# A change to a kernel

A Trainium2 kernel in raw Bass. Each change is traced through the code before it is run; then its result is given, and at the end why.

## The inputs

From the reference program:

~~~python
D_MODEL = 1024
BATCH = 1
SEQ = 1024
DEPTH = 1
RET_HEADS = 4
RET_HEAD_DIM = D_MODEL // 2 // RET_HEADS
RET_WIDTH = RET_HEADS * RET_HEAD_DIM
RET_CHUNK = 128
DN_HEADS = 4
DN_HEAD_DIM = D_MODEL // 2 // DN_HEADS
DN_WIDTH = DN_HEADS * DN_HEAD_DIM
DN_CHUNK = 64
CONV_WIDTH = 4
ROPE_THETA = 10000.0
N_GROUPS = 4
EXPERTS_PER_GROUP = 8
N_EXPERTS = N_GROUPS * EXPERTS_PER_GROUP
TOP_K = 2
D_EXPERT = D_MODEL // 2
N_MOD = 6
NORM_EPS = 1e-6
IN_COLS = 4 * RET_WIDTH + 4 * DN_WIDTH + 2 * DN_HEADS
GRID_W = 64
NA_HEAD_DIM = 64
NA_WIDTH = D_MODEL // 2
NA_HEADS = NA_WIDTH // NA_HEAD_DIM
NA_KH = 8
NA_KW = 16
GLA_HEADS = 4
GLA_VAL_WIDTH = D_MODEL - NA_WIDTH
GLA_DV = GLA_VAL_WIDTH // GLA_HEADS
GLA_DK = GLA_DV // 2
GLA_KEY_WIDTH = GLA_HEADS * GLA_DK
GLA_GATE_RANK = 16
GLA_GATE_NORM = 16.0
GLA_CHUNK = 64
D_MIX = NA_WIDTH + GLA_VAL_WIDTH
D_FF = 4 * D_MODEL
D_IN = sum(IN_SPLITS)
EPS = 1e-6
_drawn_inputs = setup_inputs
def setup_inputs(seed=0):
    out = dict(first_inputs(seed))
    for name, value in second_inputs(seed + 1).items():
        if name != "x":
            out[name + "_2"] = value
    return out
def setup_inputs(seed=0):
    import zlib
    import numpy as np
    out = dict(_drawn_inputs(seed))
    spreads = {}
    factors = {'dn_norm_w': 3.976,
     'norm2_w': 2.831,
     'b_group': 3.707,
     'b_expert': 5.624,
     'final_norm_w': 4.217,
     'ln_mix_g_2': 3.141,
     'na_rpb_2': 143.125,
     'gla_gate_bias_fwd_2': 4.309,
     'gla_gate_bias_bwd_2': 4.503,
     'gla_norm_g_2': 20.675,
     'ln_ff_g_2': 10.845,
     'ln_final_g_2': 21.625}
    for name, (base, spread) in spreads.items():
        noise = np.random.default_rng([zlib.crc32(name.encode()), seed]).standard_normal(out[name].shape)
        drawn = base * np.exp(spread * noise) if base else spread * noise
        out[name] = __import__('jax').numpy.asarray(drawn.astype(out[name].dtype))
    for name, factor in factors.items():
        out[name] = (out[name] * factor).astype(out[name].dtype)
    return out
~~~

## The kernel

This version passes the check below. Parts that the changes do not touch are left out, as marked.

~~~python
from contextlib import ExitStack, contextmanager
import numpy as np
import concourse.bass as bass
from concourse import mybir
F32 = mybir.dt.float32
I32 = mybir.dt.int32
U32 = mybir.dt.uint32
ALU = mybir.AluOpType
ACT = mybir.ActivationFunctionType
AX = mybir.AxisListType
ds = bass.ds
P = 128
T = 1024
D = 1024
NT = T // P
NK = D // P
BANK = 512
NEG = -1.0e30
EPS = 1e-6
RH = 4
DH = 128
RC = 128
DC = 64
GROUPS, PER_GROUP = 4, 8
NE = GROUPS * PER_GROUP
DE = D // 2
BLOCKS = 2 * T // P + NE
ROWS, W = 16, 64
KH, KW = 8, 16
NAH, NAD = 8, 64
DK, DV = 64, 128
DFF = 4 * D
NF = DFF // P
IN1 = 8 * 512 + 8
IN2 = 3 * 512 + 2 * 256 + 2 * 512 + 32
LEVELS = (1, 2, 4, 8, 16, 32)
def shape_constants():
# ... lines 38 to 47 left out
    c["chunk"] = same
    c["before"] = j < i[None, :]
    for b in LEVELS:
        c[f"level{b}"] = (i[None, :] // (2 * b) == j // (2 * b)) & (i[None, :] % (2 * b) >= b) & (j % (2 * b) < b)
# ... lines 52 to 58 left out
    c["token"] = j + P * np.arange(NT)[None, :]
    c["steps"] = np.repeat(P * np.arange(NT)[None, :], P, 0)
    c["inv_freq"] = np.repeat((np.float32(10000.0) ** (-np.arange(0, DH, 2, dtype=np.float32) / np.float32(DH)))[None, :], P, 0)
    q = i % W
# ... lines 63 to 67 left out
class Line:
    def __init__(self, k, name, step=1, credit=0, engine=None):
        self.k, self.step, self.count, self.engine = k, step, credit, engine
        self.sem = k.ctx.enter_context(k.nc.semaphore(name))
        self.name = name
        k.lines.append(self)
    def __call__(self, instruction):
        instruction.then_inc(self.sem, self.step)
        self.count += self.step
        loop = self.k.loop
        assert loop is None or self in loop.per, f"{self.name} is not among the loop's lines"
        return Mark(self, self.count, loop)
class Mark:
    def __init__(self, line, at, loop, ago=0):
        self.line, self.at, self.loop, self.ago = line, at, loop, ago
    def before(self, rounds):
        return Mark(self.line, self.at, self.loop, self.ago + rounds)
    def order(self):
        back = self.ago * self.loop.per[self.line] * self.line.step if self.loop else 0
        return (self.at - back) if self.loop is None or not self.loop.over else self.value()
    def value(self):
        if self.loop is None:
            return self.at
        per = self.loop.per[self.line] * self.line.step
        if self.loop.over:
            return self.at + (self.loop.n - 1) * per
        return self.loop.i * per + (self.at - self.ago * per)
class Rounds:
    def __init__(self, k, n, per):
        self.k, self.n, self.per, self.over = k, n, dict(per), False
    def __enter__(self):
        assert self.k.loop is None
        self.k.loop = self
        self.base = {line: line.count for line in self.per}
        self.fori = self.k.nc.Fori(0, self.n)
        self.i = self.fori.__enter__()
        return self
    def last(self, line, ago=1):
        return Mark(line, self.base[line] + self.per[line] * line.step, self, ago)
    def step(self, line, nth, ago=1):
        return Mark(line, self.base[line] + nth * line.step, self, ago)
    def __exit__(self, *failed):
        self.fori.__exit__(*failed)
        if failed[0] is None:
            made = {line: (line.count - self.base[line]) // line.step for line in self.per}
            assert made == self.per, "steps a round: " + ", ".join(f"{x.name} {n}" for x, n in made.items())
            for line, per in self.per.items():
                line.count = self.base[line] + self.n * per * line.step
            self.over = True
            self.k.loop = None
class Program:
    CREDIT = 256
    def __init__(self, nc, ctx, io, tap=None):
        self.nc, self.ctx, self.io, self.lines, self.loop, self.areas = nc, ctx, io, [], None, 0
        self.tap = tap
        self.v = Line(self, "vector_steps", credit=self.CREDIT, engine=nc.vector)
        self.a = Line(self, "scalar_steps", credit=self.CREDIT, engine=nc.scalar)
        self.p = Line(self, "tensor_steps", credit=self.CREDIT, engine=nc.tensor)
        self.g = Line(self, "gpsimd_steps", credit=self.CREDIT, engine=nc.gpsimd)
        for line in (self.v, self.a, self.p, self.g):
            line.engine.sem_inc(line.sem, self.CREDIT)
        self.slot = [Line(self, f"load_slot{n}", step=16) for n in range(10)]
        self.soft = [Line(self, f"soft_slot{n}", step=16) for n in range(5)]
        self.store = Line(self, "stores", step=16)
        self.passed = ctx.enter_context(nc.semaphore("waits_passed"))
    def area(self, shape, dtype=F32):
        self.areas += 1
        return self.nc.sbuf_tensor(f"area{self.areas}", list(shape), dtype)
    def wait(self, engine, *marks):
        latest = {}
        for m in marks:
            if m.line not in latest or m.order() > latest[m.line].order():
                latest[m.line] = m
        for m in latest.values():
            engine.wait_ge(m.line.sem, m.value())
    @contextmanager
    def only(self, engine, cond, line, steps):
        before = self.now(line)
        with engine.If(cond):
            yield
        assert line.count == before[0].at + steps * line.step
        with engine.Else():
            self.wait(engine, *before)
            engine.sem_inc(line.sem, steps * line.step)
    def settled(self, engine):
        engine.sem_inc(self.passed, 1)
    def now(self, *lines):
        return [Mark(x, x.count, self.loop) for x in lines]
    def meet(self):
        assert self.loop is None
        for engine in (self.nc.sync, self.nc.vector, self.nc.scalar, self.nc.tensor, self.nc.gpsimd):
            for line in self.lines:
                if line.count:
                    engine.wait_ge(line.sem, line.count)
    def rounds(self, n, **per):
        return Rounds(self, n, {self.named(k): c for k, c in per.items() if c})
    def named(self, k):
        lines = {"v": self.v, "a": self.a, "p": self.p, "g": self.g, "store": self.store}
        lines.update({f"s{n}": x for n, x in enumerate(self.slot)})
        lines.update({f"q{n}": x for n, x in enumerate(self.soft)})
        return lines[k]
    def take(self, line, after, chain):
        own = self.now(line) if chain else [m for m in after if m.line is line]
        self.wait(line.engine, *own, *[m for m in after if m.line is not line])
    def V(self, instruction, *args, after=(), chain=True, **kw):
        self.take(self.v, after, chain)
        return self.v(instruction(*args, **kw))
    def A(self, out, in_, func, after=(), chain=True, **kw):
        self.take(self.a, after, chain)
        return self.a(self.nc.scalar.activation(out, in_, func, **kw))
    def G(self, instruction, *args, after=(), **kw):
        self.take(self.g, after, True)
        return self.g(instruction(*args, **kw))
def wide(ap, axis, n):
    shape = list(ap.shape)
    shape.insert(axis, n)
    return ap.unsqueeze(axis).broadcast_to(shape)
def interleave(*streams):
    streams = list(streams)
    while streams:
        streams = [x for x in streams if next(x, x) is not x]
def spread(dram, n, parts=P):
    return bass.AP(dram.tensor, dram.offset, [[0, parts], [1, n]])
def rstd(k, out, total, n, m, eps=EPS):
    v = k.nc.vector
    m = k.V(v.tensor_scalar, out, total, 1.0 / n, eps, ALU.mult, ALU.add, after=[m])
    m = k.V(v.reciprocal, out, out, after=[m])
    return k.A(out, out, ACT.Sqrt, after=[m])
def norm_transpose(k, x, xT, scale, shift, xn_dram=None):
    nc = k.nc
    with ExitStack() as c:
        sq = c.enter_context(k.area([P, D], F32))
        xn = c.enter_context(k.area([P, D], F32))
        ss = c.enter_context(k.area([P, 2], F32))
        store = 1 if xn_dram is not None else 0
        with k.rounds(NT, a=2 + NK // 2, v=3 + NK // 2, p=2, q4=store) as r:
            i = r.i
            m = k.A(sq[:, :], x[:, ds(i, 1), :].squeeze(1), ACT.Square, accum_out=ss[:, 0:1], after=[r.step(k.v, 2)])
            m = rstd(k, ss[:, 1:2], ss[:, 0:1], D, m)
            before = [r.last(k.p)] + ([r.last(k.soft[4])] if store else [])
            m = k.V(nc.vector.tensor_scalar, xn[:, :], x[:, ds(i, 1), :].squeeze(1), ss[:, 1:2], None, ALU.mult,
                    after=[m] + before)
            if store:
                k.wait(nc.gpsimd, m)
                k.soft[4](nc.gpsimd.dma_start(xn_dram[ds(i * P, P), :], xn[:, :]))
            for half in range(2):
                bank = k.bank[half]
# ... lines 215 to 219 left out
                for q in range(4):
# ... lines 221 to 223 left out
                    if half == 0:
                        k.A(dst, src, ACT.Identity, scale=scale[:, f:f + 1],
                            bias=shift[:, f:f + 1] if shift is not None else 0.0, after=[t])
                    elif shift is not None:
                        k.V(nc.vector.tensor_scalar, dst, src, scale[:, f:f + 1], shift[:, f:f + 1],
                            ALU.mult, ALU.add, after=[t])
                    else:
                        k.V(nc.vector.tensor_scalar, dst, src, scale[:, f:f + 1], None, ALU.mult, after=[t])
    k.meet()
def load_columns(k, slot, wbuf, w, col, n, after=()):
    k.wait(k.nc.sync, *after)
    return k.slot[slot](k.nc.sync.dma_start(wbuf, w[:, ds(col, n)].rearrange("(k p) c -> p k c", p=P)))
def project(k, xT, w, col0, chunks, evacuate, v=0, a=0, g=0):
    nc = k.nc
    with ExitStack() as c:
        wbuf = [c.enter_context(k.area([P, NK, BANK], F32)) for _ in range(2)]
        def chunk(s, at, before, used):
            loaded = load_columns(k, s, wbuf[s][:, :, :], w, at * BANK + col0, BANK, after=used)
            for m in range(NT):
                k.wait(nc.tensor, *before(m))
                if m == 0:
                    k.wait(nc.tensor, loaded)
                for f in range(NK):
                    t = nc.tensor.matmul(k.bank[m][:, :], xT[:, f, m * P:(m + 1) * P], wbuf[s][:, f, :],
                                         start=f == 0, stop=f == NK - 1)
                evacuate(at, m, k.bank[m], k.p(t))
        if chunks % 2 == 0 and chunks > 2:
            with k.rounds(chunks // 2, p=2 * NT, v=2 * v, a=2 * a, g=2 * g, s0=1, s1=1) as r:
                chunk(0, r.i * 2, lambda m: [r.last(k.v), r.last(k.a)], [r.step(k.p, NT)])
                made = k.now(k.v, k.a)
                chunk(1, r.i * 2 + 1, lambda m: made, [r.last(k.p)])
        else:
            for n in range(chunks):
                made = k.now(k.v, k.a)
                chunk(n % 2, n, lambda m: made, k.now(k.p) if n > 1 else [])
    k.meet()
def modulation(k, mod, gates):
    nc, io = k.nc, k.io
    third = 2 * D
    with ExitStack() as c:
# ... lines 264 to 271 left out
        k.wait(nc.vector, bias, silu)
        with k.rounds(NK // 2, v=6, s0=1, s1=1, s2=1, s3=1, s4=1, s5=1) as r:
            for h in range(2):
                for j in range(3):
                    s = 3 * h + j
                    k.wait(nc.sync, r.step(k.v, s + 1))
                    m = k.slot[s](nc.sync.dma_start(wa[s][:, :], io["w_ada"][ds((r.i * 2 + h) * P, P), j * third:(j + 1) * third]))
                    part = acc[:, j * third:(j + 1) * third]
                    k.V(nc.vector.scalar_tensor_tensor, part, wa[s][:, :], cT[:, ds(r.i * 2 + h, 1)], part, ALU.mult, ALU.add,
                        after=[m, r.step(k.v, s - 2, ago=0) if h else r.step(k.v, s + 4)])
        done = k.now(k.v)
        k.wait(nc.tensor, *done)
        for j in range(6 * NK):
            t = nc.tensor.matmul(k.bank[0][:, j:j + 1], acc[:, j * P:(j + 1) * P], k.c("ones")[:, 0:1], start=True, stop=True)
        t = k.p(t)
        k.V(nc.vector.tensor_copy, mod[:, :], k.bank[0][:, 0:6 * NK], after=[t])
        for n, (gate, at) in enumerate(((gates[0], 2), (gates[1], 5))):
            for h in range(2):
                b = 1 + 2 * n + h
                t = k.p(nc.tensor.matmul(k.bank[b][:, :], k.c("ones"), acc[:, at * D + h * BANK:at * D + (h + 1) * BANK],
                                         start=True, stop=True))
                k.V(nc.vector.tensor_copy, gate[:, h * BANK:(h + 1) * BANK], k.bank[b][:, :], after=[t])
# ... lines 294 to 324 left out
def heads_norm(k, o, sq, ss, weight, gate, n, m, gate_mark):
    v = k.nc.vector
    h = o.shape[1]
    m = k.V(v.tensor_tensor, sq, o, o, ALU.mult, after=[m])
    m = k.V(v.tensor_reduce, ss, sq, AX.X, ALU.add, after=[m])
    m = rstd(k, ss, ss, n, m)
    m = k.V(v.tensor_tensor, o, o, wide(ss, 2, n), ALU.mult, after=[m])
    if weight is not None:
        m = k.V(v.tensor_tensor, o, o, wide(weight, 1, h), ALU.mult, after=[m])
    return k.V(v.tensor_tensor, o, o, gate, ALU.mult, after=[m, gate_mark])
def transposes(k, bank, src, n=4, after=()):
    nc = k.nc
    k.wait(nc.tensor, *after)
    for h in range(n):
        t = nc.tensor.transpose(bank[:, h * P:(h + 1) * P], src[:, h * P:(h + 1) * P], k.c("ident"))
    return k.p(t)
def retention(k, hT, mixT, cos, sin):
    nc, io = k.nc, k.io
    v = nc.vector
    with ExitStack() as c:
        sb = lambda *s: c.enter_context(k.area(list(s), F32))
        qkvg = sb(P, NT, 4 * BANK)
        def evacuate(chunk, m, bank, mark):
            dst = qkvg[:, m, ds(chunk * BANK, BANK)]
            if m % 2:
                k.V(v.tensor_copy, dst, bank[:, :], after=[mark])
            else:
                k.A(dst, bank[:, :], ACT.Copy, after=[mark])
        project(k, hT, io["w_in"], 0, 4, evacuate, v=4, a=4)
        qk, qkT, kw, t1, sT = sb(P, 2 * BANK), sb(P, 2 * BANK), sb(P, BANK), sb(P, 2 * BANK), sb(P, BANK)
# ... lines 355 to 358 left out
        gamma = [1.0 - 2.0 ** (-5.0 - h) for h in range(RH)]
        with k.rounds(NT, v=17, a=5, g=3, p=5) as r:
            i = r.i
            row = qkvg[:, ds(i, 1), :].squeeze(1)
# ... lines 363 to 421 left out
def delta(k, hT, mixT):
# ... lines 423 to 425 left out
    with ExitStack() as c:
# ... lines 427 to 430 left out
        def keep_z(chunk, m, bank, mark):
            k.A(z[:, m, :], bank[:, :], ACT.Silu, after=[mark])
# ... lines 433 to 444 left out
        with ExitStack() as c2:
# ... lines 446 to 450 left out
            for s in range(2):
                k.V(v.memset, raw[s][:, 0:3], 0.0, after=[m])
            k.wait(nc.scalar, *k.now(k.v))
            def use(r, j, s, banks, mark):
                m = k.A(raw[s][:, 3:3 + BANK], banks[0][:, :], ACT.Copy, after=[mark, r.last(k.v)])
# ... lines 456 to 501 left out
        qT, kT, kbT, qgT, eg, dec, B, at = (sb(P, BANK) for _ in range(8))
# ... lines 503 to 507 left out
        with k.rounds(NT, v=44, a=18, g=5, p=24) as r:
# ... lines 509 to 544 left out
            mB = k.V(v.tensor_tensor, B[:, :], k.bank[4][:, :], dec[:, :], ALU.mult, after=[t, md])
            mat = k.V(v.tensor_tensor, at[:, :], k.bank[5][:, :], dec[:, :], ALU.mult)
            mm = k.V(v.tensor_tensor, hd(BM[:, :]), hd(B[:, :]), wide(k.c("level1"), 1, RH), ALU.mult, after=[mB])
            mu = k.V(v.scalar_tensor_tensor, hd(U[:, :]), hd(BM[:, :]), -1.0, wide(k.c("ident"), 1, RH), ALU.mult, ALU.add, after=[mm])
            t = transposes(k, k.bank[6], BM[:, :], after=[mm])
            mx = k.V(v.scalar_tensor_tensor, hd(X[:, :]), hd(k.bank[6][:, :]), -1.0, wide(k.c("ident"), 1, RH), ALU.mult, ALU.add, after=[t])
            for b in LEVELS[1:]:
# ... lines 552 to 557 left out
                t = k.p(t)
                my = k.A(Y[:, :], k.bank[7][:, :], ACT.Copy, after=[t])
                k.wait(nc.tensor, my)
                for h in range(RH):
# ... lines 562 to 573 left out
            t = k.p(t)
            mw = k.A(nw[:, :], k.bank[7][:, :], ACT.Copy, scale=-1.0, after=[t])
            k.wait(nc.tensor, mw, mqg, mat)
            for q in range(2):
# ... lines 578 to 583 left out
                t = k.p(t)
                mv = k.A(vn[rows, :], k.bank[0][rows, :], ACT.Copy, after=[t])
                k.wait(nc.tensor, mv)
                for h in range(RH):
# ... lines 588 to 591 left out
                for h in range(RH):
                    s = slice(h * P, (h + 1) * P)
                    cs = slice(h * P + q * DC, h * P + (q + 1) * DC)
                    nc.tensor.matmul(k.bank[4][rows, s], qgT[:, cs], state[:, s], start=True, stop=False)
                    to = nc.tensor.matmul(k.bank[4][rows, s], at[rows, cs], vn[rows, s], start=False, stop=True)
                to = k.p(to)
                for h in range(RH):
                    s = slice(h * P, (h + 1) * P)
                    ms = k.V(v.scalar_tensor_tensor, state[:, s], state[:, s], gtot[:, q, ds(i, 1), h:h + 1].squeeze(1),
                             k.bank[1 + q][:, s], ALU.mult, ALU.add, after=[t, to] if h == 0 else [])
                k.wait(nc.tensor, ms)
            m = k.V(v.tensor_copy, o[:, :], k.bank[4][:, :], after=[to])
            m = heads_norm(k, hd(o[:, :]), hd(sq[:, :]), ss[:, :], dnw[:, :], hd(col(z, i)), DH, m, to)
            t = transposes(k, k.bank[5], o[:, :], after=[m])
            k.A(mixT[:, 4:6, ds(i * P, P)], k.bank[5][:, 0:2 * P].rearrange("p (h t) -> p h t", h=2), ACT.Copy, after=[t])
            k.A(mixT[:, 6:8, ds(i * P, P)], k.bank[5][:, 2 * P:].rearrange("p (h t) -> p h t", h=2), ACT.Copy)
    k.meet()
def residual(k, mixT, w, x, gate):
# ... lines 610 to 613 left out
        def add(chunk, m, bank, mark):
            dst = x[:, m, chunk * BANK:(chunk + 1) * BANK]
            if gate is None:
                k.V(nc.vector.tensor_tensor, dst, dst, bank[:, :], ALU.add, after=[mark])
                return
            t = tmp[m % 2]
            a = k.V(nc.vector.tensor_tensor, t[:, :], bank[:, :], gate[:, chunk * BANK:(chunk + 1) * BANK], ALU.mult,
                    after=[mark] + pending[m % 2])
            pending[m % 2] = [k.G(nc.gpsimd.tensor_tensor, dst, dst, t[:, :], ALU.add, after=[a])]
        project(k, mixT, w, 0, 2, add)
def route(k, h2T, gates, where, tokens, experts):
    nc, io = k.nc, k.io
    v = nc.vector
    NL = GROUPS + NE
    with ExitStack() as c:
        sb = lambda *s, dt=F32: c.enter_context(k.area(list(s), dt))
        wr, br = sb(P, NK, NL), sb(P, NL)
        lg, eq = sb(P, NT, NL), sb(P, NT, NE)
        gp, top, ix, ixf = sb(P, NT, 8), sb(P, NT, 8), sb(P, NT, 8, dt=U32), sb(P, NT, 8)
        sel = sb(P, NT, PER_GROUP)
        hot = sb(P, 2, NT, NE)
# ... lines 635 to 646 left out
        m = k.V(v.tensor_tensor, lg[:, :, :], k.bank[0][:, 0:NT * NL].rearrange("p (m e) -> p m e", m=NT),
                wide(br[:, :], 1, NT), ALU.add, after=[t, loaded])
        m1 = k.V(v.memset, gp[:, :, :], NEG)
        m = k.V(v.tensor_copy, gp[:, :, 0:GROUPS], lg[:, :, 0:GROUPS], after=[m, m1])
        for n in range(NT):
            mt = k.V(v.max, top[:, n, :], gp[:, n, :], after=[m])
            mi = k.V(v.max_index, ix[:, n, :], top[:, n, :], gp[:, n, :], after=[mt])
        m = k.V(v.tensor_copy, ixf[:, :, 0:1], ix[:, :, 0:1], after=[mi])
        m2 = k.V(v.tensor_tensor, gp[:, :, 0:GROUPS], gp[:, :, 0:GROUPS], top[:, :, 0:1].broadcast_to([P, NT, GROUPS]), ALU.subtract, after=[mi])
        m2 = k.A(gp[:, :, 0:GROUPS], gp[:, :, 0:GROUPS], ACT.Exp, after=[m2])
        mz = k.V(v.tensor_reduce, a1[:, :], gp[:, :, 0:GROUPS], AX.X, ALU.add, after=[m2])
        me = k.V(v.tensor_tensor, eq[:, :, 0:GROUPS], wide(k.c("row")[:, 0:GROUPS], 1, NT), ixf[:, :, 0:1].broadcast_to([P, NT, GROUPS]), ALU.is_equal, after=[m])
        for n in range(GROUPS):
            src = lg[:, :, GROUPS + n * PER_GROUP:GROUPS + (n + 1) * PER_GROUP]
            pick = eq[:, :, n:n + 1].broadcast_to([P, NT, PER_GROUP])
            if n == 0:
                ms = k.V(v.tensor_tensor, sel[:, :, :], src, pick, ALU.mult, after=[me])
            else:
                mp = k.V(v.tensor_tensor, both[:, :, 0:PER_GROUP], src, pick, ALU.mult, after=[ms])
                ms = k.V(v.tensor_tensor, sel[:, :, :], sel[:, :, :], both[:, :, 0:PER_GROUP], ALU.add, after=[mp])
# ... lines 667 to 681 left out
        for n in range(NT):
            for q in range(n + 1):
                t = nc.tensor.matmul(k.bank[1][:, n * NE:(n + 1) * NE], k.c("before" if q == n else "ones"), both[:, q, :],
                                     start=q == 0, stop=q == n)
        for q in range(NT):
# ... lines 687 to 690 left out
        first = sb(P, NE)
        m = k.V(v.tensor_tensor, cnt[:, :, :], k.bank[2][:, 0:NE].unsqueeze(2).broadcast_to([P, NE, NT]), wide(k.c("steps"), 1, NE), ALU.is_gt, after=[t])
        m = k.V(v.tensor_reduce, full[:, :], cnt[:, :, :], AX.X, ALU.add, after=[m])
        m = k.V(v.memset, upto[0][:, 0:16], 0.0)
# ... lines 695 to 700 left out
        m = k.V(v.tensor_tensor, first[:, :], total, full[:, :], ALU.subtract, after=[m])
        blk = sb(P, BLOCKS, NE)
        ef = sb(P, BLOCKS)
        m1 = k.V(v.tensor_tensor, blk[:, :, :], wide(total, 1, BLOCKS), k.c("row")[:, 0:BLOCKS].unsqueeze(2).broadcast_to([P, BLOCKS, NE]), ALU.is_le, after=[m])
        m1 = k.V(v.tensor_reduce, ef[:, :], blk[:, :, :], AX.X, ALU.add, after=[m1])
        m1 = k.V(v.tensor_scalar, ef[:, :], ef[:, :], float(NE - 1), None, ALU.min, after=[m1])
        k.V(v.tensor_copy, experts[:, 0:BLOCKS], ef[:, :], after=[m1])
        k.V(v.tensor_copy, experts[:, BLOCKS:], total[:, NE - 1:NE])
        rank, div, w2 = sb(P, NT), sb(P, NT), sb(P, NT, NE)
        row_of, blk_of = sb(P, NT, 2), sb(P, NT, 2)
        hp, hb = [sb(P, P) for _ in range(2)], [sb(P, BLOCKS) for _ in range(2)]
        pos = sb(P, NT, 2)
        ranks = k.bank[1][:, 0:NT * NE].rearrange("p (m e) -> p m e", m=NT)
        for j in range(2):
            m = k.V(v.tensor_tensor, w2[:, :, :], ranks, hot[:, j], ALU.mult, after=[m])
            mr = k.V(v.tensor_reduce, rank[:, :], w2[:, :, :], AX.X, ALU.add, after=[m])
            m = k.V(v.tensor_tensor, w2[:, :, :], wide(first[:, :], 1, NT), hot[:, j], ALU.mult, after=[mr])
            m = k.V(v.tensor_reduce, a1[:, :], w2[:, :, :], AX.X, ALU.add, after=[m])
            m = k.V(v.tensor_tensor, w2[:, :, 0:NT - 1], wide(rank[:, :], 2, NT - 1), wide(k.c("steps")[:, 1:NT], 1, NT), ALU.is_ge, after=[m])
            m = k.V(v.tensor_reduce, div[:, :], w2[:, :, 0:NT - 1], AX.X, ALU.add, after=[m])
            m = k.V(v.scalar_tensor_tensor, row_of[:, :, j:j + 1].squeeze(2), div[:, :], -float(P), rank[:, :], ALU.mult, ALU.add, after=[m])
            m = k.V(v.tensor_tensor, blk_of[:, :, j:j + 1].squeeze(2), div[:, :], a1[:, :], ALU.add, after=[m])
        m = k.V(v.scalar_tensor_tensor, pos[:, :, :], blk_of[:, :, :], float(P), row_of[:, :, :], ALU.mult, ALU.add, after=[m])
        k.V(v.tensor_copy, where[:, :, :], pos[:, :, :], after=[m])
        t = None
        for n in range(NT):
            for j in range(2):
                free = [t] if t is not None else []
                m1 = k.V(v.tensor_scalar, hp[j][:, :], k.c("row"), row_of[:, n, j:j + 1], None, ALU.is_equal, after=[m] + free)
                m2 = k.V(v.tensor_scalar, hb[j][:, :], k.c("row")[:, 0:BLOCKS], blk_of[:, n, j:j + 1], k.c("token")[:, n:n + 1],
                         ALU.is_equal, ALU.mult)
                k.wait(nc.tensor, m1, m2)
                t = k.p(nc.tensor.matmul(k.bank[3][:, 0:BLOCKS], hp[j][:, :], hb[j][:, :], start=n + j == 0, stop=n + j == NT))
        k.V(v.tensor_copy, tokens[:, 0:BLOCKS], k.bank[3][:, 0:BLOCKS], after=[t])
        k.V(v.memset, tokens[:, BLOCKS:], 0)
    k.meet()
def experts_pass(k, scale, shift, tokens, experts, xn, ys):
    nc, io = k.nc, k.io
    v, pe, sy, gp = nc.vector, nc.tensor, nc.sync, nc.gpsimd
    with ExitStack() as c:
        sb = lambda *s, dt=F32: c.enter_context(k.area(list(s), dt))
        w1 = [sb(P, NK, DE) for _ in range(2)]
        w3 = [sb(P, NK, DE) for _ in range(2)]
        w2 = [sb(P, DE // P, D) for _ in range(2)]
        rows = [sb(P, D) for _ in range(2)]
        idx = [sb(P, 1, dt=U32) for _ in range(2)]
        xsT = [sb(P, NK, P) for _ in range(2)]
        act, hid, hidT = (sb(P, DE) for _ in range(3))
        y = [sb(P, D) for _ in range(2)]
        PE_STEPS, ACT_STEPS, VEC_STEPS = 6, 7, 6
        def gather(at, s, after):
            m = k.G(gp.tensor_copy, idx[s][:, :], tokens[:, ds(at, 1)], after=after + k.now(k.soft[s]))
            k.wait(gp, m)
            k.settled(gp)
            return k.soft[s](gp.indirect_dma_start(out=rows[s][:, :], out_offset=None, in_=xn[:, :],
                                                   in_offset=bass.IndirectOffsetOnAxis(ap=idx[s][:, 0:1], axis=0)))
        def turn(s, half):
            return transposes(k, k.bank[half], rows[s][:, half * BANK:(half + 1) * BANK])
        def rows_out(s, half, t, before):
            for q in range(4):
                f = half * 4 + q
                src = k.bank[half][:, q * P:(q + 1) * P]
                if half:
                    m = k.V(v.tensor_scalar, xsT[s][:, f, :], src, scale[:, f:f + 1], shift[:, f:f + 1], ALU.mult, ALU.add,
                            after=[t] + before)
                else:
                    m = k.A(xsT[s][:, f, :], src, ACT.Identity, scale=scale[:, f:f + 1], bias=shift[:, f:f + 1], after=[t] + before)
            return m
        used_t = pe.value_load(experts[0:1, BLOCKS:BLOCKS + 1], min_val=0, max_val=BLOCKS)
        used_s = sy.value_load(experts[0:1, BLOCKS:BLOCKS + 1], min_val=0, max_val=BLOCKS)
        got = gather(0, 0, [])
        k.wait(pe, got)
        for half in range(2):
            rows_out(0, half, turn(0, half), [])
        k.wait(pe, *k.now(k.v, k.a))
        with k.rounds(BLOCKS // 2, s0=2, s1=2, s2=1, s3=1, q0=1, q1=1, q2=1, q3=1, g=2,
                      v=2 * VEC_STEPS, a=2 * ACT_STEPS, p=2 * PE_STEPS) as r:
            for s in range(2):
                at = r.i * 2 + s
                n = 1 - s
                there = used_s > at
                e = sy.value_load(experts[0:1, ds(at, 1)], min_val=0, max_val=NE - 1)
                for m in (r.step(k.p, PE_STEPS * s + 2), *k.now(k.slot[s], k.slot[2 + s])):
                    k.wait(sy, m)
                    k.settled(sy)
                k.slot[s](sy.dma_start(w1[s][:, :, :], io["w1"][ds(e, 1)].squeeze(0).rearrange("(k p) f -> p k f", p=P),
                                       cond=there, bounds_check="skip_entire_dma"))
                up = k.slot[s](sy.dma_start(w3[s][:, :, :], io["w3"][ds(e, 1)].squeeze(0).rearrange("(k p) f -> p k f", p=P),
                                            cond=there, bounds_check="skip_entire_dma"))
                k.wait(sy, r.step(k.p, PE_STEPS * s + 6))
                k.settled(sy)
                down = k.slot[2 + s](sy.dma_start(w2[s][:, :, :], io["w2"][ds(e, 1)].squeeze(0).rearrange("(k p) f -> p k f", p=P),
                                                  cond=there, bounds_check="skip_entire_dma"))
                got = gather(at + 1, n, [r.step(k.p, PE_STEPS * n + 5) if n else r.step(k.p, 5)])
                with k.only(pe, used_t > at, k.p, PE_STEPS):
                    if s:
                        k.wait(pe, up, rowed[0], rowed[1])
                    else:
                        k.wait(pe, up, r.step(k.a, ACT_STEPS + 5), r.step(k.v, VEC_STEPS + 5))
                    ts = []
                    for j, w in enumerate((w1[s], w3[s])):
                        for f in range(NK):
                            t = pe.matmul(k.bank[2 + j][:, :], xsT[s][:, f, :], w[:, f, :], start=f == 0, stop=f == NK - 1)
                        ts.append(k.p(t))
                    k.wait(pe, got)
                    t0 = turn(n, 0)
                    k.wait(pe, Mark(k.v, k.v.count + 1, r))
                    th = transposes(k, k.bank[4], hid[:, :])
                    t1 = turn(n, 1)
                    k.wait(pe, Mark(k.a, k.a.count + 6, r), down)
                    for h in range(2):
                        for f in range(DE // P):
                            t = pe.matmul(k.bank[5 + h][:, :], hidT[:, f * P:(f + 1) * P], w2[s][:, f, h * BANK:(h + 1) * BANK],
                                          start=f == 0, stop=f == DE // P - 1)
                    td = k.p(t)
                ma = k.A(act[:, :], k.bank[2][:, :], ACT.Silu, after=[ts[0], Mark(k.v, k.v.count - 5, r)])
                k.V(v.tensor_tensor, hid[:, :], act[:, :], k.bank[3][:, :], ALU.mult, after=[ma, ts[1]])
                rowed = [rows_out(n, 0, t0, [ts[1]]), rows_out(n, 1, t1, [ts[1]])]
                k.A(hidT[:, :], k.bank[4][:, :], ACT.Copy, after=[th])
                m1 = k.A(y[s][:, 0:BANK], k.bank[5][:, :], ACT.Copy, after=[td, r.last(k.soft[2 + s])])
                m2 = k.V(v.tensor_copy, y[s][:, BANK:], k.bank[6][:, :], after=[td, r.last(k.soft[2 + s])])
                k.wait(gp, m1, m2)
                k.soft[2 + s](gp.dma_start(ys[ds(at * P, P), :], y[s][:, :]))
    k.meet()
def combine(k, x, gates, where, ys, gate2, norm_w):
    nc = k.nc
    v = nc.vector
    with ExitStack() as c:
        sb = lambda *s, dt=F32: c.enter_context(k.area(list(s), dt))
        y = [[sb(P, D) for _ in range(2)] for _ in range(2)]
        idx = [[sb(P, 1, dt=U32) for _ in range(2)] for _ in range(2)]
        sq, ss = sb(P, D), sb(P, 2)
        with k.rounds(NT // 2, q0=2, q1=2, v=18, a=4) as r:
            for s in range(2):
                n = r.i * 2 + s
                xt = x[:, ds(n, 1), :].squeeze(1)
                for j in range(2):
                    mi = k.V(v.tensor_copy, idx[s][j][:, :], where[:, ds(n, 1), j:j + 1].squeeze(1), after=[r.last(k.soft[s])])
                    k.wait(nc.gpsimd, mi)
                    k.settled(nc.gpsimd)
                    got = k.soft[s](nc.gpsimd.indirect_dma_start(
                        out=y[s][j][:, :], out_offset=None, in_=ys[:, :],
                        in_offset=bass.IndirectOffsetOnAxis(ap=idx[s][j][:, 0:1], axis=0)))
                gt = gates[:, ds(n, 1), :].squeeze(1)
                m = k.V(v.tensor_scalar, y[s][0][:, :], y[s][0][:, :], gt[:, 0:1], None, ALU.mult, after=[got])
                m = k.V(v.scalar_tensor_tensor, y[s][0][:, :], y[s][1][:, :], gt[:, 1:2], y[s][0][:, :], ALU.mult, ALU.add, after=[m])
                m = k.V(v.tensor_tensor, y[s][0][:, :], y[s][0][:, :], gate2[:, :], ALU.mult, after=[m])
                mx = k.V(v.tensor_tensor, xt, xt, y[s][0][:, :], ALU.add, after=[m])
                m = k.A(sq[:, :], xt, ACT.Square, accum_out=ss[:, 0:1], after=[mx])
                m = rstd(k, ss[:, 1:2], ss[:, 0:1], D, m)
                k.V(v.scalar_tensor_tensor, xt, xt, ss[:, 1:2], norm_w[:, :], ALU.mult, ALU.mult, after=[m])
    k.meet()
def neighbourhood(k, nT, mixT, scratch):
    nc, io = k.nc, k.io
    v = nc.vector
    pairs = NAH // 2
    dr_w = (2 * KH - 1) * W
    with ExitStack() as c:
        sb = lambda *s: c.enter_context(k.area(list(s), F32))
        qkT = sb(P, 2 * pairs, T)
        val = sb(P, ROWS, BANK)
        def keep(r, j, s, banks, mark):
            m = k.A(qkT[:, ds(j, 1), 0:BANK].squeeze(1), banks[0][:, :], ACT.Copy, after=[mark])
            k.V(v.tensor_copy, qkT[:, ds(j, 1), BANK:].squeeze(1), banks[1][:, :], after=[mark])
        channels(k, nT, io["w_in_2"], 0, 2 * pairs, keep, p=2, v=2, a=2)
        k.meet()
        def keep_v(chunk, m, bank, mark):
            k.A(val[:, 2 * m, :], bank[:, :], ACT.Copy, after=[mark])
        project(k, nT, io["w_in_2"], 2 * BANK, 1, keep_v, a=NT)
        vv = val[:, :, :].rearrange("p (m t) c -> p m t c", t=2)
        for lo, hi, src in ((0, W, vv[W:P, 0:NT, 0, :]), (W, P, vv[0:W, 1:NT, 0, :])):
            n = NT if lo == 0 else NT - 1
            m = k.slot[0](nc.sync.dma_start(vv[lo:hi, 0:n, 1, :], src))
        bias = sb(P, pairs, dr_w)
        RW = 2 * W - 1
        k.slot[1](nc.sync.dma_start(scratch, wide(io["rpb"], 2, W)))
        k.wait(nc.sync, *k.now(k.slot[1]))
        for h in range(NAH):
            src = bass.AP(scratch.tensor, scratch.offset + h * (2 * KH - 1) * W * RW + W - 1, [[RW - 1, W], [W * RW, 2 * KH - 1], [1, W]])
            dst = bias[(h % 2) * W:(h % 2 + 1) * W, h // 2, :].rearrange("p (r c) -> p r c", c=W)
            m = k.slot[0](nc.sync.dma_start(dst, src))
        q2 = [sb(P, P) for _ in range(2)]
        sc = [sb(P, KH * W) for _ in range(2)]
        pT = [sb(P, KH * W) for _ in range(2)]
        ob = [sb(P, P) for _ in range(2)]
        st = [sb(P, 4) for _ in range(2)]
        for s in range(2):
            k.V(v.memset, q2[s][:, :], 0.0, after=[m])
        for p in range(pairs):
            b3 = bias[:, p, :].rearrange("p (r c) -> p r c", c=W)
            k.V(v.tensor_tensor, b3, b3, wide(k.c("window"), 1, 2 * KH - 1), ALU.add)
        k.meet()
        with k.rounds(ROWS, p=4 * pairs, v=5 * pairs, a=6 * pairs) as r:
            done = {}
            i = r.i
            lo = window_start(k, i)
            dr = k.nc.snap(lo - i + (KH - 1), min_val=0, max_val=KH - 1)
            for p in range(pairs):
                s = p % 2
                b = 4 * s
                before = done.get(s, [r.last(k.p)])
                k.A(q2[s][0:W, 0:W], qkT[0:W, p, ds(i * W, W)], ACT.Copy, scale=NAD ** -0.5, after=before)
                m = k.A(q2[s][W:P, W:P], qkT[W:P, p, ds(i * W, W)], ACT.Copy, scale=NAD ** -0.5)
                k.wait(nc.tensor, m, *(done.get(s) or [r.last(k.v), r.last(k.a)]))
                t = k.p(nc.tensor.matmul(k.bank[b][:, :], q2[s][:, :], qkT[:, pairs + p, ds(lo * W, KH * W)], start=True, stop=True))
                m = k.V(v.tensor_tensor, sc[s][:, :], k.bank[b][:, :], bias[:, p, ds(dr * W, KH * W)], ALU.add, after=[t])
                m = k.V(v.tensor_reduce, st[s][:, 0:1], sc[s][:, :], AX.X, ALU.max, after=[m])
# ... lines 908 to 916 left out
                t = k.p(t)
                m = k.A(ob[s][:, :], k.bank[b + 2][:, 0:P], ACT.Copy, scale=st[s][:, 3:4], after=[t, mr])
                k.wait(nc.tensor, m)
                t = k.p(nc.tensor.transpose(k.bank[b + 3][:, 0:P], ob[s][:, :], k.c("ident")))
                k.A(mixT[0:W, p, ds(i * W, W)], k.bank[b + 3][0:W, 0:W], ACT.Copy, after=[t])
                m = k.A(mixT[W:P, p, ds(i * W, W)], k.bank[b + 3][W:P, W:P], ACT.Copy)
                done[s] = [m, mr, t]
    k.meet()
def window_start(k, i):
    lo = (i - KH // 2) * (i >= KH // 2) - (i - (ROWS - KH // 2)) * (i >= ROWS - KH // 2)
    return k.nc.snap(lo, min_val=0, max_val=ROWS - KH)
def log_sigmoid(k, out, x, t, m):
    v = k.nc.vector
    m = k.A(t, x, ACT.Abs, after=[m])
    m = k.A(t, t, ACT.Exp, scale=-1.0, after=[m])
    m = k.A(t, t, ACT.Ln, bias=1.0, after=[m])
    m = k.V(v.scalar_tensor_tensor, out, x, 0.0, t, ALU.min, ALU.subtract, after=[m])
    return k.V(v.tensor_scalar, out, out, 1.0 / 16.0, None, ALU.mult, after=[m])
def gla(k, nT, mixT):
# ... lines 936 to 938 left out
    RANK = 16
    hd = lambda ap, d=DH: ap.rearrange("p (h d) -> p h d", d=d)
    with ExitStack() as c:
        sb = lambda *s: c.enter_context(k.area(list(s), F32))
        qkvr = sb(P, NT, 3 * BANK)
        def keep(chunk, m, bank, mark):
            if chunk == 2:
                k.A(qkvr[:, m, 2 * BANK:], bank[:, :], ACT.Silu, after=[mark])
            else:
                k.V(v.tensor_copy, qkvr[:, m, chunk * BANK:(chunk + 1) * BANK], bank[:, :], after=[mark])
        project(k, nT, io["w_in_2"], 3 * BANK, 3, keep)
# ... lines 950 to 983 left out
        for back in (False, True):
            sums, mask = ("after", "behind") if back else ("upto", "upto")
            zero = k.V(v.memset, state[:, :, :], 0.0, after=k.now(k.p))
            k.wait(nc.tensor, zero)
            with k.rounds(NT, p=9 if back else 8, v=25 if back else 18, a=8 if back else 5, g=1) as r:
                i = nc.snap((NT - 1) - r.i, min_val=0, max_val=NT - 1) if back else r.i
                row = qkvr[:, ds(i, 1), :].squeeze(1)
                ml = k.V(v.tensor_copy, lt[:, :], la[int(back)][:, ds(i, 1), :].squeeze(1), after=[r.last(k.p)])
                mv = k.A(vt[:, :], row[:, BANK:2 * BANK], ACT.Copy, after=[r.last(k.p)])
                k.wait(nc.tensor, ml, mv, r.last(k.v), r.last(k.a))
                nc.tensor.matmul(k.bank[0][:, 0:KW2], k.c(sums), lt[:, :], start=True, stop=True)
# ... lines 995 to 1062 left out
def mlp_up(k, nT, uT):
    nc = k.nc
    def use(r, j, s, banks, mark):
        for h in range(2):
            dst = uT[:, ds(j, 1), h * BANK:(h + 1) * BANK].squeeze(1)
            m = k.A(dst, banks[h][:, :], ACT.Relu, after=[mark])
            k.V(nc.vector.tensor_tensor, dst, dst, banks[h][:, :], ALU.mult, after=[m])
    channels(k, nT, k.io["w_ff1"], 0, NF, use, p=2, v=4, a=4)
    k.meet()
def mlp_down(k, uT, x_dram, out_dram):
    nc = k.nc
    v = nc.vector
    with ExitStack() as c:
# ... lines 1076 to 1079 left out
        with k.rounds(NK, s0=1, s1=1, s2=1, q4=1, p=4, a=1, v=3) as r:
            cols = ds(r.i * P, P)
            t = None
            k.wait(nc.sync, r.last(k.soft[4]))
            mx = k.slot[2](nc.sync.dma_start(xc[:, :, :], x_dram[:, cols].rearrange("(m p) c -> p m c", p=P)))
            for s in range(2):
                k.wait(nc.sync, r.step(k.p, s + 1))
                rows = k.io["w_ff2"][s * (DFF // 2):(s + 1) * (DFF // 2), cols]
                loaded = k.slot[s](nc.sync.dma_start(w[s][:, :, :], rows.rearrange("(f p) c -> p f c", p=P)))
                k.wait(nc.tensor, loaded, *([r.last(k.v), r.last(k.a)] if s == 0 else []))
                for f in range(NF // 2):
                    for h in range(2):
# ... lines 1092 to 1117 left out
def load_rows(k, x, dram):
    return k.slot[8](k.nc.sync.dma_start(x[:, :, :], dram.rearrange("(m p) c -> p m c", p=P)))
def build(nc, io, out, tap=None):
    with ExitStack() as ctx:
# ... lines 1122 to 1124 left out
        k.bank = [ctx.enter_context(nc.psum_tensor(f"bank{n}", [P, BANK], F32)) for n in range(8)]
# ... lines 1126 to 1129 left out
        at, where_const = 0, {}
# ... lines 1131 to 1134 left out
        xn_rows = nc.dram_tensor("xn_rows", [T, D], F32, kind="Internal").ap()
        y_rows = nc.dram_tensor("y_rows", [BLOCKS * P, D], F32, kind="Internal").ap()
        x_rows = [nc.dram_tensor(f"x_rows{n}", [T, D], F32, kind="Internal").ap() for n in range(4)]
        rpb_rows = nc.dram_tensor("rpb_rows", [NAH, 2 * KH - 1, W, 2 * W - 1], F32, kind="Internal").ap()
# ... lines 1139 to 1145 left out
        where, tokens = sb(P, NT, 2, dt=U32), sb(P, BLOCKS + 1, dt=U32)
        experts = sb(P, BLOCKS + 1, dt=I32)
        hT = sb(P, NK, T)
        def with_x(source, *steps):
            with k.area([P, NT, D], F32) as x:
                loaded = load_rows(k, x, source)
                k.wait(nc.vector, loaded)
                k.wait(nc.scalar, loaded)
                for step in steps:
                    step(x)
                k.meet()
        def to(dram):
            def step(x):
                k.wait(nc.sync, *k.now(k.v, k.g))
                k.store(nc.sync.dma_start(dram.rearrange("(m p) c -> p m c", p=P), x[:, :, :]))
            return step
# ... lines 1162 to 1222 left out
def kernel(**inputs):
    import concourse.bacc as bacc
    from concourse.bass_utils import run_bass_kernel_spmd as run
    arrays = arrays_of({n: np.asarray(v) for n, v in inputs.items()})
    nc = bacc.Bacc("TRN2", target_bir_lowering=False, num_devices=1)
    io = {n: nc.dram_tensor(f"in_{n}", a.shape, mybir.dt.from_np(a.dtype), kind="ExternalInput").ap() for n, a in arrays.items()}
    out = nc.dram_tensor("out", [1, T, D], F32, kind="ExternalOutput").ap()
    build(nc, io, out)
    result = run(nc, [{f"in_{n}": a for n, a in arrays.items()}], core_ids=[0])
    return result.results[0]["out"]
~~~

## The check

Each version is built for the chip and then run in the instruction-level simulator with its race detector on. The run must end, and the outputs must be finite and agree with the reference within bounds. A version can fail by a data race, a semaphore race, a deadlock, NaN or inf, wrong values, a read of memory that it has not written, or a refusal by the build. The simulator fills memory that was never written with NaN and refuses most reads of bytes that still belong to an earlier tile.

## Change 1, to the kernel above

~~~diff
--- before.py
+++ after.py
@@ -124,11 +124,11 @@
         self.a = Line(self, "scalar_steps", credit=self.CREDIT, engine=nc.scalar)
         self.p = Line(self, "tensor_steps", credit=self.CREDIT, engine=nc.tensor)
         self.g = Line(self, "gpsimd_steps", credit=self.CREDIT, engine=nc.gpsimd)
-        for line in (self.v, self.a, self.p, self.g):
+        self.slot = [Line(self, f"load_slot{n}", step=16, credit=self.CREDIT, engine=nc.sync) for n in range(10)]
+        self.store = Line(self, "stores", step=16, credit=self.CREDIT, engine=nc.sync)
+        for line in self.lines:
             line.engine.sem_inc(line.sem, self.CREDIT)
-        self.slot = [Line(self, f"load_slot{n}", step=16) for n in range(10)]
         self.soft = [Line(self, f"soft_slot{n}", step=16) for n in range(5)]
-        self.store = Line(self, "stores", step=16)
         self.passed = ctx.enter_context(nc.semaphore("waits_passed"))
     def area(self, shape, dtype=F32):
         self.areas += 1
@@ -141,13 +141,13 @@
         for m in latest.values():
             engine.wait_ge(m.line.sem, m.value())
     @contextmanager
-    def only(self, engine, cond, line, steps):
+    def only(self, engine, cond, line, steps, after=()):
         before = self.now(line)
         with engine.If(cond):
             yield
         assert line.count == before[0].at + steps * line.step
         with engine.Else():
-            self.wait(engine, *before)
+            self.wait(engine, *before, *after)
             engine.sem_inc(line.sem, steps * line.step)
     def settled(self, engine):
         engine.sem_inc(self.passed, 1)
@@ -749,7 +749,7 @@
         y = [sb(P, D) for _ in range(2)]
         PE_STEPS, ACT_STEPS, VEC_STEPS = 6, 7, 6
         def gather(at, s, after):
-            m = k.G(gp.tensor_copy, idx[s][:, :], tokens[:, ds(at, 1)], after=after + k.now(k.soft[s]))
+            m = k.G(gp.tensor_copy, idx[s][:, :], tokens[:, ds(at, 1)], after=after)
             k.wait(gp, m)
             k.settled(gp)
             return k.soft[s](gp.indirect_dma_start(out=rows[s][:, :], out_offset=None, in_=xn[:, :],
@@ -773,7 +773,8 @@
         for half in range(2):
             rows_out(0, half, turn(0, half), [])
         k.wait(pe, *k.now(k.v, k.a))
-        with k.rounds(BLOCKS // 2, s0=2, s1=2, s2=1, s3=1, q0=1, q1=1, q2=1, q3=1, g=2,
+        k.wait(gp, *k.now(k.p))
+        with k.rounds(BLOCKS // 2, s0=2, s1=2, s2=1, s3=1, s4=1, s5=1, q0=1, q1=1, g=2,
                       v=2 * VEC_STEPS, a=2 * ACT_STEPS, p=2 * PE_STEPS) as r:
             for s in range(2):
                 at = r.i * 2 + s
@@ -791,8 +792,8 @@
                 k.settled(sy)
                 down = k.slot[2 + s](sy.dma_start(w2[s][:, :, :], io["w2"][ds(e, 1)].squeeze(0).rearrange("(k p) f -> p k f", p=P),
                                                   cond=there, bounds_check="skip_entire_dma"))
-                got = gather(at + 1, n, [r.step(k.p, PE_STEPS * n + 5) if n else r.step(k.p, 5)])
-                with k.only(pe, used_t > at, k.p, PE_STEPS):
+                got = gather(at + 1, n, [r.step(k.p, PE_STEPS * s + 5)])
+                with k.only(pe, used_t > at, k.p, PE_STEPS, after=[got]):
                     if s:
                         k.wait(pe, up, rowed[0], rowed[1])
                     else:
@@ -817,10 +818,10 @@
                 k.V(v.tensor_tensor, hid[:, :], act[:, :], k.bank[3][:, :], ALU.mult, after=[ma, ts[1]])
                 rowed = [rows_out(n, 0, t0, [ts[1]]), rows_out(n, 1, t1, [ts[1]])]
                 k.A(hidT[:, :], k.bank[4][:, :], ACT.Copy, after=[th])
-                m1 = k.A(y[s][:, 0:BANK], k.bank[5][:, :], ACT.Copy, after=[td, r.last(k.soft[2 + s])])
-                m2 = k.V(v.tensor_copy, y[s][:, BANK:], k.bank[6][:, :], after=[td, r.last(k.soft[2 + s])])
-                k.wait(gp, m1, m2)
-                k.soft[2 + s](gp.dma_start(ys[ds(at * P, P), :], y[s][:, :]))
+                m1 = k.A(y[s][:, 0:BANK], k.bank[5][:, :], ACT.Copy, after=[td, r.last(k.slot[4 + s])])
+                m2 = k.V(v.tensor_copy, y[s][:, BANK:], k.bank[6][:, :], after=[td, r.last(k.slot[4 + s])])
+                k.wait(nc.scalar, m1, m2)
+                k.slot[4 + s](nc.scalar.dma_start(ys[ds(at * P, P), :], y[s][:, :]))
     k.meet()
 def combine(k, x, gates, where, ys, gate2, norm_w):
     nc = k.nc
~~~

### Trace

**Step 1. Hunks in order.**
- `Program.__init__`: `slot` and `store` move above the credit loop, with `credit=256, engine=nc.sync`. Eleven more semaphores get `sem_inc(256)`; `soft` stays at 0.
- `only`: new `after`, waited on in the `Else`.
- `gather`: `k.now(k.soft[s])` is dropped. This concerns `idx`, `rows` and `soft[0..1]`.
- Before the rounds: `k.wait(gp, *k.now(k.p))`. The dictionary gets s4=1, s5=1 and loses q2, q3.
- In the loop: the gather waits for `r.step(k.p, PE_STEPS * s + 5)`, and `only` gets `after=[got]`.
- Tail: the `ys` store moves from gpsimd with `soft[2+s]` to scalar with `slot[4+s]`.

**Step 2. Do the counts still agree with the semaphores?** At `for line in self.lines`, the list holds v, a, p, g, ten slots and `store`; every one has an engine, so no `None.sem_inc` occurs. `soft` is made later with count 0 and no increment. A slot's first DMA gives mark 272, which needs the 256 and all 16. `meet` now also waits for unused slots at 256, which sync has delivered. Sync, which issues the printed loads, delivers each credit ahead of them.

**Step 3. Is the credit legal on a DMA semaphore?** The Trainium skill's page on DMA advises a dedicated semaphore that "must be 0 at first DMA use", with waits at multiples of 16. Here it stands at 256 at first use, so the first half of that advice is not kept. All waits stay at multiples of 16, and completion adds onto whatever stands there, with the target raised by the same 256. By arithmetic no wait opens early. Whether some checker enforces the zero start is not shown by the code; a residual risk remains.

**Step 4. Which PE step frees `rows[n]`?** Within one block the PE marks are: ts[0]=1, ts[1]=2, t0=3, th=4, t1=5, td=6. Block s runs `turn(n, ...)` with n=1-s, so `rows[1]` is last read at step 5 of block 0 and `rows[0]` at step 11. The new wait is 5 for s=0 (writes `rows[1]`) and 11 for s=1 (writes `rows[0]`), each a round ago, which is the exact last reader. The old code used 11 and then 5, leaning on gpsimd order.

**Step 5. First trip.** Let B be the PE count at loop entry. Round 0, s=0 waits for B+5-12=B-7, already met; `rows[1]` and `idx[1]` have no earlier user. Round 0, s=1 waits for B+11-12=B-1, while the prologue's second transpose, reading `rows[0]`, is mark B. Does that leave a race? The added `k.wait(gp, *k.now(k.p))` waits for B itself before the loop, and that closes it. A middle trip, i=10, s=0: threshold B+120-7=B+113, which is step 5 of round 9's block 0. Last trip, i=23, s=1: B+276-1=B+275, step 11 of round 22; this gather reads `tokens[:, 48]`, set to 0 in `route`.

**Step 6. `idx[n]` overwritten while the old gather reads it?** The direct gpsimd wait on the soft line is gone. When the branch is taken, `k.wait(pe, got)` stands before `turn(n, 0)`, so step 5 follows the gather's full completion. When it is skipped, the `Else` waits `*before, *after` with `got`, then adds 6. Either path puts PE step 5 or 11 behind the same-slot gather, and gpsimd waits for that number before `tensor_copy`. The prologue's gather is covered through `k.wait(pe, got)`, the transposes and the new gpsimd wait. Without the `Else` addition skipped blocks would have raced; it is there.

**Step 7. Semaphore race on `soft[n]`?** PE waits for the value of gather j. Gather j+1 is issued only after PE has passed that wait and made step 5. So two gathers are never in flight on one line, and the skill's warning about two DMAs sharing a semaphore does not bite. For `passed`, no printed wait uses it.

**Step 8. `ys` store on scalar.** `slot[4+s]` is counted once per round, matching s4=1 and s5=1; `soft[2..3]` are not stepped in this loop, matching the removed q2, q3. The store follows `k.wait(nc.scalar, m1, m2)`, so both halves of `y[s]` are complete, scalar's own included. In the next round m1 and m2 wait for `r.last(k.slot[4 + s])`, value base+16i: in round 0 the base, in round 1 base+16. The next DMA of that line starts after both waiters pass, so increments do not overlap a wait. `modulation` uses slots 4 and 5 from sync earlier; `experts_pass` runs behind later `meet` calls in the printed stages, so those loads are finished.
Operand legality: SBUF to DRAM, F32 to F32, no cast or accumulate, issued from ACT, which the skill lists as an HWDGE issuer. The row address comes from `r.i`, as in scalar's other dynamic operands.

**Step 9. Deadlock through scalar?** Scalar now waits for m2. Vector's order is hid (needs ma), four rows_out (t1), m2 (td). td needs scalar step 6, hidT, which is before m1. m2 needs nothing behind scalar's new wait. The `Else` wait for `got` depends on gpsimd, which needs only the previous round's PE steps. Weight loads on sync need previous PE steps too. No cycle appears.

**Step 10. Did the weaker gather gate protect anything else?** At s=0 gpsimd may now run ahead of previous step 11. It writes only `idx[1]` and `rows[1]`; banks 0 and 1 are guarded by PE's waits for `ACT_STEPS + 5` and `VEC_STEPS + 5`. `tokens` and `xn` are read only here. The store used to make gpsimd wait for m1 and m2; the gather's destinations do not touch `y`. In `combine`, reads of `ys` follow `k.meet()`, which waits for slots 4 and 5 on gpsimd.

**Step 11. Left-out lines.** `build`, `channels` and parts of `route` are not fully visible; whether another engine uses a slot line before sync's credit cannot be seen and is not guessed.

**Step 12. Weighing.** No printed line leaves an access unordered. The riskiest new access is the `idx[n]`/`rows[n]` rewrite without its own soft wait, closed by `after=[got]` in the `Else` and by `k.wait(gp, *k.now(k.p))` for the first trip. The lesser doubt is the nonzero start of DMA semaphores, from Step 3. The forecast is a pass.

Verdict before the run: it passes the check (chance of passing: 77 in 100).

### Result

The version passed the check.

## Why change 1 passed

A near version failed with a data race:

~~~text
RaceCondition: Single-core race (core 0)
WRITE(area141) without proper synchronization with prior op READ(area141) which is PE instruction #2393, but this WRITE is only synchronized with PE instructions through #2392. The current op is SDMA packets on SWDGE queue 0 (qPoolDynamic) engines 0,1,2,3,4,5,6,7,8,9,10,11,12,13,14,15 (#10 on engine 0).
Prior Instruction I-4882 :  PE Matmult out=[dt.float32@bank1_set:[[512, 128], [1, 128]]] in=[dt.float32@area1_set:[[2722, 128], [1, 128]], dt.float32@area141_set+512:[[1024, 128], [1, 128]]] start_tensor_calc=True stop_tensor_calc=True is_transpose=True tile_size=(128, 128) tile_position=(0, 0) 
[cut]
~~~

From that version to this one:

~~~diff
--- before.py
+++ after.py
@@ -774,4 +774,5 @@
             rows_out(0, half, turn(0, half), [])
         k.wait(pe, *k.now(k.v, k.a))
+        k.wait(gp, *k.now(k.p))
         with k.rounds(BLOCKS // 2, s0=2, s1=2, s2=1, s3=1, s4=1, s5=1, q0=1, q1=1, g=2,
                       v=2 * VEC_STEPS, a=2 * ACT_STEPS, p=2 * PE_STEPS) as r:
@@ -792,5 +793,5 @@
                 down = k.slot[2 + s](sy.dma_start(w2[s][:, :, :], io["w2"][ds(e, 1)].squeeze(0).rearrange("(k p) f -> p k f", p=P),
                                                   cond=there, bounds_check="skip_entire_dma"))
-                got = gather(at + 1, n, [r.step(k.p, PE_STEPS * n + 5) if n else r.step(k.p, 5)])
+                got = gather(at + 1, n, [r.step(k.p, PE_STEPS * s + 5)])
                 with k.only(pe, used_t > at, k.p, PE_STEPS, after=[got]):
                     if s:
~~~

The weak place is the first rewrite of `rows[0]`. Let B be the PE count at loop entry. The prologue's `turn(0, 1)` reads `rows[0]` and is mark B. In round 0, block 1, `r.step(k.p, PE_STEPS * s + 5)` resolves to B+11-12 = B-1, one mark short. The added `k.wait(gp, *k.now(k.p))` waits for B before the loop. From round 1 on, block 1 waits for the previous round's step 11, the last reader of `rows[0]`.

The near version lacks that wait. Its gathers in round 0 wait for B-1 (block 0) and B-7 (block 1), so gpsimd knows PE only through B-1. The message fits: the unordered read is a transpose into `bank1` from `area141_set+512`, the first of half 1, #2393, and the write is synchronised only through #2392, likely the end of half 0. `area141` is likely `rows[0]`. The near version's later rounds were already covered, since block 0 waited for step 11; the changed step expression alone would still leave B-1.

In the kernel before the change, `k.wait(gp, m1, m2)` before the `ys` store put gpsimd behind block 0's PE work. Moving the store to scalar removed it. The rule, a write must be ordered after the last read, comes from the message; the counts come from the code.

The trace in hindsight. The forecast was right. Step 5 decided it: it found threshold B-1 against the reader at B and named the wait that closes it; the near version's message supports this. Recounted: B+113 for i=10 in block 0, B+275 for i=23 in block 1, and 48 blocks in 24 rounds all hold. The result settles step 3's doubt for the check only, and only for the lines that got the credit: the `slot` and `store` semaphores, starting at 256, pass there, while the skill asks for 0 at first DMA use, and the chip stays open (not run). Step 8's claim that `experts_pass` follows later `meet` calls rests partly on left-out `build` lines. Step 6's remark that skipped blocks would race without the `Else` wait is not run.

To carry over. When a store moves to another engine's queue, list the waits that leave the old queue with it, and recount the first round's one-round-ago thresholds against the prologue's last reader of each buffer.
